# A change to a kernel

A Trainium2 kernel in Tile. Each change is traced through the code before it is run; then its result is given, and at the end why.

## The inputs

From the reference program:

~~~python
D_MODEL = 1024
BATCH = 1
SEQ = 1024
DEPTH = 2
N_META = 16
N_MIXERS = 2
N_A_LAYERS = (DEPTH + 1) // 2
N_B_LAYERS = DEPTH // 2
SC_WIDTH = 3
D_RNN = 1280
RG_BLOCKS = 10
RG_BLOCK_DIM = D_RNN // RG_BLOCKS
RG_CONV_WIDTH = 4
RG_C = 8.0
D_FF = 2816
FFN_CONV_WIDTH = 3
RMS_EPS = 1e-6
kernel_name = "hybrid_shortconv_rglru_convffn"
_first_inputs = setup_inputs
_narrow_inputs = setup_inputs
~~~

The reference program's inputs, by name, type and shape:

~~~text
x: float32 [1, 1024, 1024]
meta_tokens: float32 [16, 1024]
norm_mix_g: float32 [2, 1024]
norm_ffn_g: float32 [2, 1024]
final_norm_g: float32 [1024]
sc_w_in: float32 [1, 1024, 3072]
sc_conv_w: float32 [1, 3, 1024]
sc_w_out: float32 [1, 1024, 1024]
rg_w_in: float32 [1, 1024, 2560]
rg_conv_w: float32 [1, 4, 1280]
rg_conv_b: float32 [1, 1280]
rg_w_gate_a: float32 [1, 10, 128, 128]
rg_b_gate_a: float32 [1, 1280]
rg_w_gate_x: float32 [1, 10, 128, 128]
rg_b_gate_x: float32 [1, 1280]
rg_lambda: float32 [1, 1280]
rg_w_out: float32 [1, 1280, 1024]
ffn_w_up: float32 [2, 1024, 5632]
ffn_conv_w: float32 [2, 3, 5632]
ffn_w_down: float32 [2, 2816, 1024]
~~~

## The kernel

This version passes the check below.

~~~python
from contextlib import ExitStack
import concourse.bass as bass
import concourse.tile as tile
from concourse import mybir
from concourse._compat import with_exitstack
FP32 = mybir.dt.float32
F32R = mybir.dt.float32r
AF = mybir.ActivationFunctionType
ALU = mybir.AluOpType
ENG = mybir.EngineType
P = 128
D = 1024
KD = D // P
N_META = 16
SEQ = 1024
T = SEQ + N_META
D_RNN = 1280
NR = D_RNN // P
D_FF = 2816
NF = D_FF // P
EPS = 1e-6
ALL = (0, 260)
TAIL = (8, 258)
OUT = (N_META, 256)
ORDER = (1, 2, 6, 5, 7, 4, 3)
NJ = KD // 2
SC_GROUPS = (4, 4)
RG_GROUPS = (6, 4)
FF_GROUPS = ((9, 9, 4), (9, 10, 3))
LAST = ("ffn_w_down", 1, 2)
PIECE = 4
def sc_units():
    out = []
    for i in range(0, KD, 2):
        out += [("cv", i, KD + i, 2 * KD + i), ("cv", i + 1, KD + i + 1, 2 * KD + i + 1), ("b", i, i, i + 1)]
    return out
def rg_units():
    return [("rg", i, NR + i, i) for i in range(NR)]
def ff_units():
    return [("ff", i, i, NF + i) for i in range(NF)]
def unit_block(name, layer, m0, m1):
    tiles = []
    for odd, m in ((1, m0), (1, m1), (0, m1), (0, m0)):
        tiles += [(2 * j + odd, m) for j in range(NJ)]
    return (name, layer, tiles)
def unit_order(u0, n):
    out = [(u0, 1)]
    for u in range(u0, n):
        out += [(u, p) for p in (2, 6, 5, 7)]
        if u < n - 1:
            out.append((u + 1, 1))
        out += [(u, p) for p in (4, 3)]
    return out
def down_block(name, layer, groups, g):
    k0, n = sum(groups[:g]), groups[g]
    ks = range(k0, k0 + n)
    if (name, layer, g) == LAST:
        return (name, layer, [(k, m) for m in range(KD) for k in ks])
    return (name, layer, [(k, m + i) for m in range(0, KD, 2) for k in ks for i in range(2)])
def stages():
    return [
        ("sc_w_in", 0, sc_units(), "sc_w_out", SC_GROUPS),
        ("ffn_w_up", 0, ff_units(), "ffn_w_down", FF_GROUPS[0]),
        ("rg_w_in", 0, rg_units(), "rg_w_out", RG_GROUPS),
        ("ffn_w_up", 1, ff_units(), "ffn_w_down", FF_GROUPS[1]),
    ]
def plan():
    out = []
    for name, layer, units, down, groups in stages():
        out += [unit_block(name, layer, m0, m1) for _, _, m0, m1 in units]
        if name == "rg_w_in":
            out += [("gates", i, [None, None]) for i in range(NR)]
        for g in range(len(groups)):
            out.append(down_block(down, layer, groups, g))
    return out
def block_cols(b):
    return len(b[2]) * P
SMALL = {}
def _lay_out_small():
    at = 0
    for name, n in (
        ("g_mix0", KD), ("g_ffn0", KD), ("g_mix1", KD), ("g_ffn1", KD), ("g_fin", KD),
        ("sc_conv", 3 * KD), ("ff_conv0", 6 * NF), ("ff_conv1", 6 * NF), ("rg_conv", 4 * NR),
        ("rg_conv_b", NR), ("b_a", NR), ("b_x", NR), ("lam", NR),
    ):
        SMALL[name] = (at, n)
        at += n
    return at
N_SMALL = _lay_out_small()
@with_exitstack
def trunk_kernel(ctx: ExitStack, tc: tile.TileContext, xt: bass.AP, small: bass.AP, ws: bass.AP, out: bass.AP):
    nc = tc.nc
    keep = ctx.enter_context(tc.tile_pool(name="keep", bufs=1))
    wpool = ctx.enter_context(tc.tile_pool(name="wpool", bufs=2))
    xpool = ctx.enter_context(tc.tile_pool(name="xpool", bufs=28))
    rpool = ctx.enter_context(tc.tile_pool(name="rpool", bufs=9))
    dram = ctx.enter_context(tc.tile_pool(name="dram", bufs=1, space=bass.MemoryType.DRAM))
    psum = ctx.enter_context(tc.tile_pool(name="psum", bufs=4, space=bass.MemoryType.PSUM))
    ctx.enter_context(tc.manual_schedule(engines={ENG.PE}))
    def banks():
        return psum.tile([P, 2, 512], FP32, tag="ps", name="ps")
    def row(name, dtype=FP32):
        return rpool.tile([P, T], dtype, tag="row", name=name, padded_shape=[P, T + 4])
    def wide_row(name):
        return rpool.tile([P, T + 4], FP32, tag="row", name=name)
    def half(t, off, tok, s):
        a, n = tok
        return t[:, off + a:off + a + 4 * n].rearrange("p (b s n) -> p b s n", b=2, s=2)[:, :, s, :]
    def flat(t, n):
        return t[:, :2 * n].rearrange("p (b n) -> p b n", b=2)
    cv = keep.tile([P, N_SMALL], FP32, name="cv")
    nc.scalar.dma_start(cv, small)
    def col(name, i):
        at, n = SMALL[name]
        return cv[:, at + i:at + i + 1]
    ones = keep.tile([P, P], F32R, name="ones")
    nc.gpsimd.memset(ones.bitcast(FP32), 1.0 / D)
    eps = keep.tile([P, 1], FP32, name="eps")
    nc.gpsimd.memset(eps, EPS)
    rn = keep.tile([P, T], FP32, name="rn")
    sp8 = keep.tile([P, NR], FP32, name="sp8")
    nsp8 = keep.tile([P, NR], FP32, name="nsp8")
    def softplus_lam():
        with tc.tile_pool(name="lamp", bufs=1) as lp:
            at, n = SMALL["lam"]
            lam = cv[:, at:at + n]
            z = lp.tile([P, NR], FP32, name="z")
            w = lp.tile([P, NR], FP32, name="w")
            w2 = lp.tile([P, NR], FP32, name="w2")
            acc = lp.tile([P, NR], FP32, name="lacc")
            nc.vector.scalar_tensor_tensor(z, lam, -1.0, lam, op0=ALU.mult, op1=ALU.max)
            nc.scalar.activation(z, z, AF.Exp, scale=-1.0)
            nc.vector.tensor_scalar_add(w, z, 2.0)
            nc.vector.reciprocal(w, w)
            nc.vector.tensor_mul(w, w, z)
            nc.vector.tensor_mul(w2, w, w)
            nc.vector.tensor_scalar(acc, w2, 2.0 / 17.0, 2.0 / 15.0, op0=ALU.mult, op1=ALU.add)
            for d in (13.0, 11.0, 9.0, 7.0, 5.0, 3.0, 1.0):
                nc.vector.tensor_mul(acc, acc, w2)
                nc.vector.tensor_scalar_add(acc, acc, 2.0 / d)
            nc.vector.tensor_mul(acc, acc, w)
            nc.vector.tensor_scalar(w2, lam, -1.0, 0.0, op0=ALU.mult, op1=ALU.max)
            nc.vector.tensor_add(acc, acc, w2)
            nc.vector.tensor_scalar_mul(sp8, acc, 8.0)
            nc.vector.tensor_scalar_mul(nsp8, acc, -8.0)
    blocks = plan()
    offsets = [0]
    for b in blocks:
        offsets.append(offsets[-1] + P * block_cols(b))
    index = {}
    for q, b in enumerate(blocks):
        index.setdefault((b[0], b[1]), []).append(q)
    def block(q):
        return ws[offsets[q]:offsets[q + 1]].rearrange("(p n) -> p n", p=P)
    C = NJ * P
    def fetch(q, at, n):
        raw = wpool.tile([P, C], FP32, tag="wraw", name="wraw", bufs=5)
        nc.sync.dma_start(raw[:, :n], block(q)[:, at:at + n])
        return raw
    def split_weights(src, n):
        hi = wpool.tile([P, C], F32R, tag="whi", name="whi", bufs=6)
        lo = wpool.tile([P, C], F32R, tag="wlo", name="wlo", bufs=6)
        nc.scalar.copy(hi[:, :n], src)
        nc.vector.tensor_sub(lo[:, :n], src, hi[:, :n].bitcast(FP32))
        return hi, lo
    def staging(tag):
        return wpool.tile([P, T], FP32, tag=tag, name=tag, bufs=1)
    def plain_piece(q, at, n):
        state = {}
        def load():
            state["raw"] = fetch(q, at, n)
        return load, lambda: split_weights(state["raw"][:, :n], n)
    def raw_piece(q, at, n):
        state = {}
        def load():
            state["raw"] = wpool.tile([P, n], FP32, tag="wgate", name="wgate", bufs=2)
            nc.sync.dma_start(state["raw"], block(q)[:, at:at + n])
        return load, lambda: state["raw"]
    def unit_pieces(q):
        st = {}
        def load(p):
            if p == 1:
                st[11] = fetch(q, 3 * C, C)
                st["s13"] = staging("s13")
                nc.sync.dma_start(st["s13"][:, :2 * C], block(q)[:, 2 * C:4 * C])
                nc.gpsimd.dma_start(st["s13"][:, :2 * C], block(q)[:, C:3 * C], accum_op=ALU.add)
            elif p == 2:
                st[12] = fetch(q, 0, C)
            elif p == 4:
                st[22] = fetch(q, C, C)
        def make(p):
            if p == 6:
                s24 = st["s24"] = staging("s24")
                nc.vector.tensor_add(s24[:, :C], st["s13"][:, :C], st[11])
                nc.vector.tensor_add(s24[:, C:2 * C], s24[:, :C], st[12])
            src = {
                1: lambda: st[11], 2: lambda: st[12], 4: lambda: st[22],
                5: lambda: st["s13"][:, :C], 7: lambda: st["s13"][:, C:2 * C],
                6: lambda: st["s24"][:, :C], 3: lambda: st["s24"][:, C:2 * C],
            }[p]()
            return split_weights(src, C)
        return {p: (lambda p=p: load(p), lambda p=p: make(p)) for p in ORDER}
    program = []
    def step(pieces, fn):
        program.append((pieces, fn))
    def hook(fn):
        program.append((None, fn))
    def run():
        pieces = []
        for ps, _ in program:
            pieces += [p for p in ps or () if p not in pieces]
        made, state = {}, {"loaded": 0, "made": 0}
        def ahead(i, last):
            while state["loaded"] < min(max(i + 9, last + 1), len(pieces)):
                pieces[state["loaded"]][0]()
                state["loaded"] += 1
            while state["made"] < min(max(i + 6, last + 1), len(pieces)):
                p = pieces[state["made"]]
                made[p] = p[1]()
                state["made"] += 1
        for ps, fn in program:
            if ps is None:
                fn()
                continue
            if ps:
                at = [pieces.index(p) for p in ps]
                ahead(min(at), max(at))
            fn(*[made[p] for p in ps])
    def square(h, m, tok, engine, sq=None):
        a, e = tok[0], tok[0] + 4 * tok[1]
        if m == 0:
            nc.scalar.activation(rn[:, a:e], h[:, a:e], AF.Square)
            return
        sq = row("sq") if sq is None else sq
        nc.scalar.activation(sq[:, a:e], h[:, a:e], AF.Square)
        engine.tensor_add(rn[:, a:e], rn[:, a:e], sq[:, a:e])
    def temp(dtype=FP32):
        return wpool.tile([P, 2 * ALL[1]], dtype, tag="tt", name="tt", bufs=3)
    def add_norm(tok, after=None):
        a0, n = tok
        for b in range(2):
            parts = {}
            a = a0 + 2 * n * b
            def first(a=a, parts=parts):
                ah, al = temp(F32R), temp(F32R)
                nc.scalar.copy(ah[:, :2 * n], rn[:, a:a + 2 * n])
                nc.vector.tensor_sub(al[:, :2 * n], rn[:, a:a + 2 * n], ah[:, :2 * n].bitcast(FP32))
                parts["x"] = ah, al
            def second(a=a, parts=parts):
                ps = banks()
                for s in range(2):
                    for q, x in enumerate(parts["x"]):
                        nc.tensor.matmul(ps[:, s, :n], lhsT=ones, rhs=x[:, s * n:(s + 1) * n], start=(q == 0), stop=(q == 1))
                r = rn[:, a:a + 2 * n]
                nc.scalar.activation(r.rearrange("p (s n) -> p s n", s=2), ps[:, :, :n], AF.Sqrt, bias=eps)
                nc.vector.reciprocal(r, r)
                if after is not None:
                    after(a, a + 2 * n)
            hook(first)
            step((), second)
    X = {}
    def split_x(src, n):
        t = xpool.tile([P, 4 * ALL[1]], F32R, tag="x", name="x")
        hi, lo = t[:, :2 * n], t[:, 2 * ALL[1]:2 * ALL[1] + 2 * n]
        nc.scalar.copy(flat(hi, n), src)
        nc.vector.tensor_sub(flat(lo, n), src, flat(hi, n).bitcast(FP32))
        return hi, lo
    def quarters(h0, h1, tok):
        return [half(h, 0, tok, s) for h in (h0, h1) for s in range(2)]
    def plain_operands(j, h0, h1, tok, gain):
        a, n = tok
        for m, h in ((2 * j, h0), (2 * j + 1, h1)):
            nc.scalar.activation(h[:, a:a + 4 * n], h[:, a:a + 4 * n], AF.Copy, scale=col(gain, m))
        for p, b in zip((1, "12", 2, 3), quarters(h0, h1, tok)):
            X[p, j] = split_x(b, n)
    def sum_operands(j, h0, h1, tok):
        n = tok[1]
        b11, b12, b21, b22 = quarters(h0, h1, tok)
        t1, t2 = flat(temp(), n), flat(temp(), n)
        nc.vector.tensor_sub(t1, b11, b12)
        nc.vector.scalar_tensor_tensor(t2, t1, -1.0, b22, op0=ALU.mult, op1=ALU.subtract)
        X[6, j] = split_x(t2, n)
        X[5, j] = split_x(t1, n)
        t3 = flat(temp(), n)
        nc.vector.tensor_sub(t3, b22, b12)
        X[7, j] = split_x(t3, n)
        t4 = flat(temp(), n)
        nc.vector.scalar_tensor_tensor(t4, t2, -1.0, b21, op0=ALU.mult, op1=ALU.subtract)
        X[4, j] = split_x(t4, n)
    def up(name, layer, units, tok, n_plain, new_out, finish, between=lambda u: None, in_last=()):
        a, n = tok
        bank, outs = {}, {}
        qs = index[name, layer]
        def plain_unit(u, jobs, w):
            (a12l, a22l, a21l, a11l) = w
            rows_of = ((a11l, a12l), (a21l, a22l))
            for m, b, j in jobs:
                if j == 0:
                    bank[u, m, b] = banks()
                ps = bank[u, m, b]
                c, t = slice(j * P, (j + 1) * P), slice(b * n, (b + 1) * n)
                for s in range(2):
                    k = 0
                    for odd, (hi, lo) in enumerate(rows_of[m]):
                        xh, xl = X[((1, "12"), (2, 3))[odd][s], j]
                        for wt, x in ((hi, xh), (hi, xl), (lo, xh)):
                            nc.tensor.matmul(
                                ps[:, s, :n], lhsT=wt[:, c], rhs=x[:, t],
                                start=(j == 0 and k == 0), stop=(j == NJ - 1 and k == 5),
                            )
                            k += 1
                if j == NJ - 1:
                    with tc.high_priority():
                        if u not in outs:
                            outs[u] = [new_out(u, 0), new_out(u, 1)]
                        to, off = outs[u][m]
                        to = to[:, off + a + 2 * b * n:off + a + 2 * (b + 1) * n].rearrange("p (s n) -> p s n", s=2)
                        nc.scalar.activation(to, ps[:, :, :n], AF.Copy, scale=(1.0, -1.0)[m])
                        del bank[u, m, b]
        def product(u, p, w):
            which = {1: "a", 6: "a", 7: "a", 4: "a", 2: "b", 5: "c", 3: "c"}[p]
            first, last = p in (1, 2, 5), p in (4, 2, 3)
            if first:
                bank[u, which] = banks()
            ps = bank[u, which]
            hi, lo = w
            for j in range(NJ):
                c = slice(j * P, (j + 1) * P)
                xh, xl = X[p, j]
                for b in range(2):
                    t = slice(b * n, (b + 1) * n)
                    for r, (wt, x) in enumerate(((hi, xh), (hi, xl), (lo, xh))):
                        nc.tensor.matmul(
                            ps[:, b, :n], lhsT=wt[:, c], rhs=x[:, t],
                            start=(first and j == 0 and r == 0), stop=(last and j == NJ - 1 and r == 2),
                            skip_group_check=True,
                        )
            with tc.high_priority():
                take(u, p)
        def take(u, p):
            def quarter(m, s):
                t, off = outs[u][m]
                return half(t, off, tok, s)
            ga, gb, gc = (bank[u, k][:, :, :n] if (u, k) in bank else None for k in "abc")
            if p == 1:
                outs[u] = [new_out(u, 0)]
                nc.scalar.copy(quarter(0, 0), ga)
            elif p == 2:
                nc.vector.tensor_add(quarter(0, 0), gb, quarter(0, 0))
            elif p == 6:
                nc.scalar.copy(quarter(0, 1), ga)
            elif p == 7:
                outs[u].append(new_out(u, 1))
                nc.scalar.copy(quarter(1, 1), ga)
                nc.vector.tensor_add(quarter(1, 1), gc, quarter(1, 1))
            elif p == 4:
                nc.scalar.copy(quarter(1, 0), ga)
            elif p == 3:
                nc.vector.tensor_add(quarter(0, 1), gc, quarter(0, 1))
        def finish_unit(u):
            for k in "abc":
                bank.pop((u, k), None)
            finish(u, *(t for t, _ in outs.pop(u)))
        spots = [(m, b) for m in range(2) for b in range(2)]
        for u in range(n_plain):
            pieces = tuple(plain_piece(qs[u], c * C, C) for c in range(4))
            if u == 0:
                jobs = [(m, b, j) for j in range(NJ) for m, b in spots]
            else:
                jobs = [(m, b, j) for m, b in spots for j in range(NJ)]
            step(pieces, lambda *w, u=u, jobs=jobs: plain_unit(u, jobs, w))
        yield
        for u in range(n_plain):
            between(u)
            hook(lambda u=u: finish_unit(u))
        pieces = {u: unit_pieces(qs[u]) for u in range(n_plain, len(units))}
        calls = list(in_last)
        for u, p in unit_order(n_plain, len(units)):
            step((pieces[u][p],), lambda w, u=u, p=p: product(u, p, w))
            if u == len(units) - 1 and calls:
                hook(calls.pop(0))
            if p == 3:
                between(u)
                hook(lambda u=u: finish_unit(u))
        for c in calls:
            hook(c)
    def down(name, layer, groups, zd, tok, residual, ready, at=lambda g, m: None):
        a, n = tok
        e = a + 4 * n
        z, h = {}, {}
        starts = [sum(groups[:g]) for g in range(len(groups) + 1)]
        def bring(k):
            s = staging(("s13", "s24")[k % 2])
            nc.gpsimd.dma_start(s[:, a:e], zd[k][:, a:e])
            hi = xpool.tile([P, 4 * ALL[1]], F32R, tag="x", name="zh")
            lo = xpool.tile([P, 4 * ALL[1]], F32R, tag="x", name="zl")
            nc.scalar.copy(hi[:, a:e], s[:, a:e])
            nc.vector.tensor_sub(lo[:, a:e], s[:, a:e], hi[:, a:e].bitcast(FP32))
            z[k] = hi, lo
        def bring_some(ks):
            return lambda: [bring(k) for k in ks]
        def get_rows(ms):
            for m in ms:
                h[m] = row("h")
                nc.sync.dma_start(h[m][:, a:e], residual(m)[:, a:e])
        def products(ps, w, g, c):
            t = slice(a + c * n, a + (c + 1) * n)
            for i, (hi, lo, at_) in enumerate(w):
                zh, zl = z[starts[g] + i]
                k = slice(at_ * P, (at_ + 1) * P)
                for r, (wt, x) in enumerate(((hi, zh), (hi, zl), (lo, zh))):
                    nc.tensor.matmul(ps, lhsT=wt[:, k], rhs=x[:, t], start=(i == 0 and r == 0), stop=(i == len(w) - 1 and r == 2))
        ps_of = {}
        def pair(g, m, c, w):
            k1 = groups[g]
            for i in range(c, min(c + 2, k1)):
                zh, zl = z[starts[g] + i]
                for r in range(2):
                    k = slice((2 * (i - c) + r) * P, (2 * (i - c) + r + 1) * P)
                    for b in range(2):
                        if i == 0:
                            ps_of[r, b] = banks()
                        ps = ps_of[r, b]
                        for s in range(2):
                            t = slice(a + (2 * b + s) * n, a + (2 * b + s + 1) * n)
                            for q, (wt, x) in enumerate(((0, zh), (0, zl), (1, zh))):
                                nc.tensor.matmul(
                                    ps[:, s, :n], lhsT=w[wt][:, k], rhs=x[:, t],
                                    start=(i == 0 and q == 0), stop=(i == k1 - 1 and q == 2),
                                )
                        if i == k1 - 1:
                            t = h[m + r][:, a + 2 * b * n:a + 2 * (b + 1) * n].rearrange("p (s n) -> p s n", s=2)
                            with tc.high_priority():
                                nc.vector.tensor_add(t, ps[:, :, :n], t)
                    if i == k1 - 1 and g == len(groups) - 1:
                        ready(m + r, h)
        def last_in_chunks(g, *parts):
            k = groups[g]
            w = [(hi, lo, c) for hi, lo in parts for c in range(PIECE)]
            end = None
            for c in range(4):
                t = slice(a + c * n, a + (c + 1) * n)
                for m in range(KD):
                    if m == 4 and c:
                        end()
                    ps = banks()
                    products(ps[:, 0, :n], w[m * k:(m + 1) * k], g, c)
                    with tc.high_priority():
                        nc.vector.tensor_add(h[m][:, t], ps[:, 0, :n], h[m][:, t])
                    end = ready(m, h, c, t) or end
            end()
        def steps():
            hook(lambda: get_rows(range(2)))
            for g, k in enumerate(groups):
                q = index[name, layer][g]
                if (name, layer, g) == LAST:
                    step(tuple(plain_piece(q, c * C, C) for c in range(k * KD // PIECE)), lambda *w, g=g: last_in_chunks(g, *w))
                    break
                new = list(range(starts[g + 1], starts[g + 2])) if g + 1 < len(groups) else []
                for m in range(0, KD, 2):
                    if g == 0 and m + 2 < KD:
                        hook(lambda m=m: get_rows([m + 2, m + 3]))
                    if m == 2:
                        hook(bring_some(new[:14 - k]))
                        new = new[14 - k:]
                    for c in range(0, k, 2):
                        w = min(2, k - c) * 2 * P
                        step((plain_piece(q, (m * k + 2 * c) * P, w),), lambda w, g=g, m=m, c=c: pair(g, m, c, w))
                        if m == KD - 2:
                            hook(bring_some(new[:2]))
                            new = new[2:]
                    if m == KD - 2:
                        hook(bring_some(new))
                    at(g, m)
        first = list(range(groups[0]))
        return steps, [bring_some(first[i:i + 2]) for i in range(0, len(first), 2)]
    def conv(t, cin, off, wname, at, taps, a, e):
        for k in range(taps - 2, -1, -1):
            s = off - (taps - 1) + k
            nc.vector.scalar_tensor_tensor(
                t[:, a:e], cin[:, a + s:e + s], col(wname, at + k), t[:, a:e], op0=ALU.mult, op1=ALU.add
            )
    def spilled(name, n):
        return [dram.tile([P, T], FP32, name=f"{name}{i}") for i in range(n)]
    def next_operands(hd, tok, gain):
        a, e = tok[0], tok[0] + 4 * tok[1]
        def ready(m, h):
            nc.sync.dma_start(hd[m][:, a:e], h[m][:, a:e])
            square(h[m], m, tok, nc.vector if m >= KD - 2 else nc.gpsimd)
            j = m // 2
            if m % 2:
                plain_operands(j, h[m - 1], h[m], tok, gain)
            if m in (1, 3):
                sum_operands(j, h[m - 1], h[m], tok)
            if m == KD - 1:
                for j in (NJ - 2, NJ - 1):
                    sum_operands(j, h[2 * j], h[2 * j + 1], tok)
        return ready
    rn2 = {}
    def first_operands():
        h = {}
        for m in range(KD):
            h[m] = row("h")
            nc.sync.dma_start(h[m], xt[:, m, :])
            square(h[m], m, ALL, nc.vector, staging(("s13", "s24")[m % 2]))
            if m % 2:
                plain_operands(m // 2, h[m - 1], h[m], ALL, "g_mix0")
        for j in range(NJ):
            sum_operands(j, h[2 * j], h[2 * j + 1], ALL)
    def sc_out(u, m):
        if sc_units()[u][0] == "b" or m == 0:
            return row("c"), 0
        t = wide_row("cin")
        nc.gpsimd.memset(t[:, :2], 0.0)
        return t, 2
    zd0 = spilled("zsc", KD)
    us = {}
    def sc_finish(u, t0, t1):
        kind, i = sc_units()[u][:2]
        if kind == "cv":
            c, cin = t0, t1[:, 2:T + 2]
            nc.vector.scalar_tensor_tensor(cin, c, -1.0, cin, op0=ALU.mult, op1=ALU.mult)
            nc.vector.tensor_mul(cin, cin, rn2[0])
            nc.scalar.activation(c, cin, AF.Copy, scale=col("sc_conv", 3 * i + 2))
            conv(c, t1, 2, "sc_conv", 3 * i, 3, 0, T)
            nc.vector.tensor_mul(c, c, rn)
            us[i] = c
            return
        for k, (t, sign) in enumerate(((t0, 1.0), (t1, -1.0))):
            nc.vector.scalar_tensor_tensor(t, t, sign, us.pop(i + k), op0=ALU.mult, op1=ALU.mult)
            nc.sync.dma_start(zd0[i + k], t)
    def square_rn(a, e):
        if not rn2:
            rn2[0] = row("rn2")
        nc.vector.tensor_mul(rn2[0][:, a:e], rn[:, a:e], rn[:, a:e])
    hd = [spilled(f"h{i}_", KD) for i in range(3)]
    def mixer_then(up_args, norm, down_args, extra=None, at=None):
        steps, brings = down(*down_args, **({"at": at} if at else {}))
        gen = up(*up_args, **dict(extra or {}, in_last=brings))
        next(gen)
        add_norm(*norm)
        for _ in gen:
            pass
        steps()
    hook(first_operands)
    mixer_then(
        ("sc_w_in", 0, sc_units(), ALL, 2, sc_out, sc_finish), (ALL, square_rn),
        ("sc_w_out", 0, SC_GROUPS, zd0, ALL, lambda m: xt[:, m, :], next_operands(hd[0], ALL, "g_ffn0")),
    )
    def ffn(layer, tok, otok, src, ready):
        zd = spilled(f"zff{layer}_", NF)
        wconv = f"ff_conv{layer}"
        a, e = tok[0], T
        oa = otok[0]
        def new_out(u, m):
            t = wide_row("cin")
            if a == 0:
                nc.gpsimd.memset(t[:, :2], 0.0)
            return t, 2
        def finish(u, g, v):
            ts = []
            for part, (cin, sign) in enumerate(((g, 1.0), (v, -1.0))):
                c = cin[:, a + 2:e + 2]
                nc.vector.scalar_tensor_tensor(c, c, sign, rn[:, a:e], op0=ALU.mult, op1=ALU.mult)
                at = 3 * (part * NF + u)
                t = row("t")
                nc.scalar.activation(t[:, oa:], cin[:, oa + 2:e + 2], AF.Copy, scale=col(wconv, at + 2))
                conv(t, cin, 2, wconv, at, 3, oa, e)
                if part == 0:
                    nc.scalar.activation(t[:, oa:], t[:, oa:], AF.Silu)
                ts.append(t)
            tg, tv = ts
            nc.vector.tensor_mul(tv[:, oa:], tv[:, oa:], tg[:, oa:])
            nc.sync.dma_start(zd[u][:, oa:], tv[:, oa:])
        mixer_then(
            ("ffn_w_up", layer, ff_units(), tok, 1, new_out, finish), (tok,),
            ("ffn_w_down", layer, FF_GROUPS[layer], zd, otok, lambda m: src[m], ready),
        )
    hook(softplus_lam)
    ffn(0, ALL, ALL, hd[0], next_operands(hd[1], ALL, "g_mix1"))
    zd1 = spilled("zrg", NR)
    rg = {}
    gate_pieces = [raw_piece(q, 0, 2 * P) for layer in range(NR) for q in index["gates", layer]]
    def rg_out(u, m):
        if m:
            return row("g"), 0
        t = wide_row("cin")
        nc.gpsimd.memset(t[:, :3], 0.0)
        return t, 3
    def rg_finish(i, cin, g):
        r = cin[:, 3:T + 3]
        nc.vector.tensor_mul(r, r, rn)
        u = row("u")
        nc.scalar.activation(u, r, AF.Identity, scale=col("rg_conv", 4 * i + 3), bias=col("rg_conv_b", i))
        conv(u, cin, 3, "rg_conv", 4 * i, 4, 0, T)
        nc.vector.scalar_tensor_tensor(g, g, -1.0, rn, op0=ALU.mult, op1=ALU.mult)
        rg[i] = u, g
    def gates(i, w):
        u, g = rg.pop(i)
        n = ALL[1]
        ra, ix, th = row("ra"), row("ix"), row("th")
        for q, (bias, got) in enumerate((("b_a", ra), ("b_x", ix))):
            c = slice(q * P, (q + 1) * P)
            for b in range(2):
                ps = banks()
                for s in range(2):
                    t = slice((2 * b + s) * n, (2 * b + s + 1) * n)
                    nc.tensor.matmul(ps[:, s, :n], lhsT=w[:, c], rhs=u[:, t], start=True, stop=True)
                t = got[:, 2 * b * n:2 * (b + 1) * n].rearrange("p (s n) -> p s n", s=2)
                with tc.high_priority():
                    nc.scalar.activation(t, ps[:, :, :n], AF.Sigmoid, bias=col(bias, i))
        nc.gpsimd.tensor_mul(ix, ix, u)
        nc.scalar.activation(th, ra, AF.Tanh, scale=sp8[:, i:i + 1])
        nc.scalar.activation(ra, ra, AF.Exp, scale=nsp8[:, i:i + 1])
        nc.scalar.activation(u, ra, AF.Square)
        nc.vector.scalar_tensor_tensor(th, u, 1.0, th, op0=ALU.add, op1=ALU.mult)
        nc.scalar.activation(th, th, AF.Sqrt)
        a = TAIL[0]
        nc.scalar.activation(g[:, a:], g[:, a:], AF.Gelu_apprx_tanh)
        nc.vector.tensor_mul(ix, ix, th)
        nc.vector.tensor_tensor_scan(th, ra, ix, 0.0, op0=ALU.mult, op1=ALU.add)
        nc.vector.tensor_mul(g[:, a:], th[:, a:], g[:, a:])
        nc.sync.dma_start(zd1[i][:, a:], g[:, a:])
    def add_gates(i):
        step((gate_pieces[i],), lambda w: gates(i, w))
    mixer_then(
        ("rg_w_in", 0, rg_units(), ALL, 1, rg_out, rg_finish), (ALL,),
        ("rg_w_out", 0, RG_GROUPS, zd1, TAIL, lambda m: hd[1][m], next_operands(hd[2], TAIL, "g_ffn1")),
        extra={"between": lambda u: add_gates(u - 1) if u else None},
        at=lambda g, m: add_gates(NR - 1) if (g, m) == (0, 0) else None,
    )
    def give_out(m, h, t):
        nc.vector.scalar_tensor_tensor(h[m][:, t], h[m][:, t], col("g_fin", m), rn[:, t], op0=ALU.mult, op1=ALU.mult)
        nc.sync.dma_start(out[:, m, t.start - N_META:t.stop - N_META], h[m][:, t])
    def last_ready(m, h, c, t):
        n = t.stop - t.start
        if m == 0:
            nc.scalar.activation(rn[:, t], h[m][:, t], AF.Square)
        else:
            sq = wpool.tile([P, 2 * ALL[1]], FP32, tag="tt", name="sq", bufs=3)
            nc.scalar.activation(sq[:, :n], h[m][:, t], AF.Square)
            (nc.vector if c == 3 else nc.gpsimd).tensor_add(rn[:, t], rn[:, t], sq[:, :n])
        if m < KD - 1:
            return None
        def end():
            ps = banks()
            nc.tensor.matmul(ps[:, 0, :n], lhsT=ones.bitcast(FP32), rhs=rn[:, t], start=True, stop=True)
            nc.scalar.activation(rn[:, t], ps[:, 0, :n], AF.Sqrt, bias=eps)
            nc.vector.reciprocal(rn[:, t], rn[:, t])
            for m in range(KD):
                give_out(m, h, t)
        return end
    ffn(1, TAIL, OUT, hd[2], last_ready)
    run()
def _by_channel(v):
    import numpy as _np
    v = _np.asarray(v)
    rows = v.reshape(-1, v.shape[-1] // P, P)
    return rows.transpose(2, 1, 0).reshape(P, -1)
def _block(inputs, b):
    import numpy as _np
    if b[0] == "gates":
        both = [inputs["rg_w_gate_a"][0, b[1]], inputs["rg_w_gate_x"][0, b[1]]]
        return _np.concatenate(both, axis=1)
    name, layer, tiles = b
    w = inputs[name][layer]
    return _np.concatenate([w[k * P:(k + 1) * P, m * P:(m + 1) * P] for k, m in tiles], axis=1)
def kernel(**inputs):
    import numpy as _np
    import concourse.bacc as _bacc
    from concourse.bass_utils import run_bass_kernel_spmd as _run
    inputs = {k: _np.asarray(v) for k, v in inputs.items()}
    tokens = _np.concatenate([inputs["meta_tokens"], inputs["x"][0]], axis=0)
    xt = _np.ascontiguousarray(tokens.T.reshape(KD, P, T).transpose(1, 0, 2))
    parts = {
        "g_mix0": inputs["norm_mix_g"][0], "g_ffn0": inputs["norm_ffn_g"][0],
        "g_mix1": inputs["norm_mix_g"][1], "g_ffn1": inputs["norm_ffn_g"][1],
        "g_fin": inputs["final_norm_g"], "sc_conv": inputs["sc_conv_w"][0],
        "ff_conv0": inputs["ffn_conv_w"][0], "ff_conv1": inputs["ffn_conv_w"][1],
        "rg_conv": inputs["rg_conv_w"][0], "rg_conv_b": inputs["rg_conv_b"][0],
        "b_a": inputs["rg_b_gate_a"][0], "b_x": inputs["rg_b_gate_x"][0], "lam": inputs["rg_lambda"][0],
    }
    small = _np.ascontiguousarray(_np.concatenate([_by_channel(parts[n]) for n in SMALL], axis=1))
    ws = _np.concatenate([_block(inputs, b).reshape(-1) for b in plan()])
    arrays = {"in_xt": xt, "in_small": small, "in_ws": ws}
    nc = _bacc.Bacc("TRN2", target_bir_lowering=False, num_devices=1)
    args = [nc.dram_tensor(n, a.shape, mybir.dt.from_np(a.dtype), kind="ExternalInput").ap() for n, a in arrays.items()]
    args.append(nc.dram_tensor("out_0", (P, KD, SEQ), FP32, kind="ExternalOutput").ap())
    with tile.TileContext(nc) as tc:
        trunk_kernel(tc, *args)
    r = _run(nc, [arrays], core_ids=[0])
    got = r.results[0]["out_0"]
    return _np.ascontiguousarray(got.transpose(2, 1, 0).reshape(1, SEQ, D))
~~~

## The check

Each version is built for the chip and then run in the instruction-level simulator with its race detector on. The run must end, and the outputs must be finite and agree with the reference within bounds. A version can fail by a data race, a semaphore race, a deadlock, NaN or inf, wrong values, a read of memory that it has not written, or a refusal by the build. The simulator fills memory that was never written with NaN and refuses most reads of bytes that still belong to an earlier tile. Tile gives a tile its slot at its first write; tiles of one tag take their slots in the order in which the code first writes them, while other ready work may be reordered; a deadlock over slots is found when the kernel is built.

## Change 1, to the kernel above

~~~diff
--- before.py
+++ after.py
@@ -27,6 +27,7 @@
 SC_GROUPS = (4, 4)
 RG_GROUPS = (6, 4)
 FF_GROUPS = ((9, 9, 4), (9, 10, 3))
+PLAIN = {("sc_w_in", 0): 2, ("ffn_w_up", 0): 1, ("rg_w_in", 0): 1, ("ffn_w_up", 1): 1}
 LAST = ("ffn_w_down", 1, 2)
 PIECE = 4
 def sc_units():
@@ -38,11 +39,11 @@
     return [("rg", i, NR + i, i) for i in range(NR)]
 def ff_units():
     return [("ff", i, i, NF + i) for i in range(NF)]
-def unit_block(name, layer, m0, m1):
-    tiles = []
-    for odd, m in ((1, m0), (1, m1), (0, m1), (0, m0)):
-        tiles += [(2 * j + odd, m) for j in range(NJ)]
-    return (name, layer, tiles)
+def unit_block(name, layer, m0, m1, plain):
+    quads = [[(2 * j + 1, m0), (2 * j + 1, m1), (2 * j, m1), (2 * j, m0)] for j in range(NJ)]
+    if plain:
+        return (name, layer, [t for q in quads for t in q])
+    return (name, layer, [q[i] for i in range(4) for q in quads])
 def unit_order(u0, n):
     out = [(u0, 1)]
     for u in range(u0, n):
@@ -59,15 +60,15 @@
     return (name, layer, [(k, m + i) for m in range(0, KD, 2) for k in ks for i in range(2)])
 def stages():
     return [
-        ("sc_w_in", 0, sc_units(), "sc_w_out", SC_GROUPS),
-        ("ffn_w_up", 0, ff_units(), "ffn_w_down", FF_GROUPS[0]),
-        ("rg_w_in", 0, rg_units(), "rg_w_out", RG_GROUPS),
-        ("ffn_w_up", 1, ff_units(), "ffn_w_down", FF_GROUPS[1]),
+        ("sc_w_in", 0, sc_units(), PLAIN["sc_w_in", 0], "sc_w_out", SC_GROUPS),
+        ("ffn_w_up", 0, ff_units(), PLAIN["ffn_w_up", 0], "ffn_w_down", FF_GROUPS[0]),
+        ("rg_w_in", 0, rg_units(), PLAIN["rg_w_in", 0], "rg_w_out", RG_GROUPS),
+        ("ffn_w_up", 1, ff_units(), PLAIN["ffn_w_up", 1], "ffn_w_down", FF_GROUPS[1]),
     ]
 def plan():
     out = []
-    for name, layer, units, down, groups in stages():
-        out += [unit_block(name, layer, m0, m1) for _, _, m0, m1 in units]
+    for name, layer, units, n_plain, down, groups in stages():
+        out += [unit_block(name, layer, m0, m1, u < n_plain) for u, (_, _, m0, m1) in enumerate(units)]
         if name == "rg_w_in":
             out += [("gates", i, [None, None]) for i in range(NR)]
         for g in range(len(groups)):
@@ -210,21 +211,21 @@
         for ps, _ in program:
             pieces += [p for p in ps or () if p not in pieces]
         made, state = {}, {"loaded": 0, "made": 0}
-        def ahead(i, last):
-            while state["loaded"] < min(max(i + 9, last + 1), len(pieces)):
+        def ahead(i, last, loads=9, makes=6):
+            while state["loaded"] < min(max(i + loads, last + 1), len(pieces)):
                 pieces[state["loaded"]][0]()
                 state["loaded"] += 1
-            while state["made"] < min(max(i + 6, last + 1), len(pieces)):
+            while state["made"] < min(max(i + makes, last + 1), len(pieces)):
                 p = pieces[state["made"]]
                 made[p] = p[1]()
                 state["made"] += 1
-        for ps, fn in program:
+        for q, (ps, fn) in enumerate(program):
             if ps is None:
                 fn()
                 continue
             if ps:
                 at = [pieces.index(p) for p in ps]
-                ahead(min(at), max(at))
+                ahead(min(at), max(at), *((3, 2) if min(at) < NJ - 1 else ()))
             fn(*[made[p] for p in ps])
     def square(h, m, tok, engine, sq=None):
         a, e = tok[0], tok[0] + 4 * tok[1]
@@ -268,11 +269,17 @@
     def quarters(h0, h1, tok):
         return [half(h, 0, tok, s) for h in (h0, h1) for s in range(2)]
     def plain_operands(j, h0, h1, tok, gain):
-        a, n = tok
+        n = tok[1]
+        for i, (p, b) in enumerate(zip((1, "12", 2, 3), quarters(h0, h1, tok))):
+            g = col(gain, 2 * j + i // 2)
+            t = xpool.tile([P, 4 * ALL[1]], F32R, tag="x", name="x")
+            hi, lo = X[p, j] = t[:, :2 * n], t[:, 2 * ALL[1]:2 * ALL[1] + 2 * n]
+            nc.scalar.activation(flat(hi, n), b, AF.Copy, scale=g)
+            nc.vector.scalar_tensor_tensor(flat(lo, n), b, g, flat(hi, n).bitcast(FP32), op0=ALU.mult, op1=ALU.subtract)
+    def apply_gain(j, h0, h1, tok, gain):
+        a, e = tok[0], tok[0] + 4 * tok[1]
         for m, h in ((2 * j, h0), (2 * j + 1, h1)):
-            nc.scalar.activation(h[:, a:a + 4 * n], h[:, a:a + 4 * n], AF.Copy, scale=col(gain, m))
-        for p, b in zip((1, "12", 2, 3), quarters(h0, h1, tok)):
-            X[p, j] = split_x(b, n)
+            nc.scalar.activation(h[:, a:e], h[:, a:e], AF.Copy, scale=col(gain, m))
     def sum_operands(j, h0, h1, tok):
         n = tok[1]
         b11, b12, b21, b22 = quarters(h0, h1, tok)
@@ -287,25 +294,25 @@
         t4 = flat(temp(), n)
         nc.vector.scalar_tensor_tensor(t4, t2, -1.0, b21, op0=ALU.mult, op1=ALU.subtract)
         X[4, j] = split_x(t4, n)
-    def up(name, layer, units, tok, n_plain, new_out, finish, between=lambda u: None, in_last=()):
+    def up(name, layer, units, tok, n_plain, new_out, finish, between=lambda u: None, in_last=(), before_pair=lambda j: None, after_plain=lambda: None):
         a, n = tok
         bank, outs = {}, {}
         qs = index[name, layer]
-        def plain_unit(u, jobs, w):
-            (a12l, a22l, a21l, a11l) = w
-            rows_of = ((a11l, a12l), (a21l, a22l))
-            for m, b, j in jobs:
+        def plain_unit(u, j, w):
+            for m, b in ((0, 0), (0, 1), (1, 0), (1, 1)):
                 if j == 0:
                     bank[u, m, b] = banks()
                 ps = bank[u, m, b]
-                c, t = slice(j * P, (j + 1) * P), slice(b * n, (b + 1) * n)
+                t = slice(b * n, (b + 1) * n)
                 for s in range(2):
                     k = 0
-                    for odd, (hi, lo) in enumerate(rows_of[m]):
+                    for odd in range(2):
+                        c = ((3, 0), (2, 1))[m][odd]
+                        hi, lo = (x[:, c * P:(c + 1) * P] for x in w)
                         xh, xl = X[((1, "12"), (2, 3))[odd][s], j]
                         for wt, x in ((hi, xh), (hi, xl), (lo, xh)):
                             nc.tensor.matmul(
-                                ps[:, s, :n], lhsT=wt[:, c], rhs=x[:, t],
+                                ps[:, s, :n], lhsT=wt, rhs=x[:, t],
                                 start=(j == 0 and k == 0), stop=(j == NJ - 1 and k == 5),
                             )
                             k += 1
@@ -361,24 +368,24 @@
             for k in "abc":
                 bank.pop((u, k), None)
             finish(u, *(t for t, _ in outs.pop(u)))
-        spots = [(m, b) for m in range(2) for b in range(2)]
         for u in range(n_plain):
-            pieces = tuple(plain_piece(qs[u], c * C, C) for c in range(4))
+            for j in range(NJ):
+                if u == 0:
+                    hook(lambda j=j: before_pair(j))
+                step((plain_piece(qs[u], j * C, C),), lambda w, u=u, j=j: plain_unit(u, j, w))
             if u == 0:
-                jobs = [(m, b, j) for j in range(NJ) for m, b in spots]
-            else:
-                jobs = [(m, b, j) for m, b in spots for j in range(NJ)]
-            step(pieces, lambda *w, u=u, jobs=jobs: plain_unit(u, jobs, w))
-        yield
-        for u in range(n_plain):
-            between(u)
-            hook(lambda u=u: finish_unit(u))
+                hook(after_plain)
         pieces = {u: unit_pieces(qs[u]) for u in range(n_plain, len(units))}
         calls = list(in_last)
         for u, p in unit_order(n_plain, len(units)):
             step((pieces[u][p],), lambda w, u=u, p=p: product(u, p, w))
             if u == len(units) - 1 and calls:
                 hook(calls.pop(0))
+            if (u, p) == (n_plain, 6):
+                yield
+                for v in range(n_plain):
+                    between(v)
+                    hook(lambda v=v: finish_unit(v))
             if p == 3:
                 between(u)
                 hook(lambda u=u: finish_unit(u))
@@ -399,10 +406,6 @@
             z[k] = hi, lo
         def bring_some(ks):
             return lambda: [bring(k) for k in ks]
-        def get_rows(ms):
-            for m in ms:
-                h[m] = row("h")
-                nc.sync.dma_start(h[m][:, a:e], residual(m)[:, a:e])
         def products(ps, w, g, c):
             t = slice(a + c * n, a + (c + 1) * n)
             for i, (hi, lo, at_) in enumerate(w):
@@ -420,6 +423,8 @@
                     for b in range(2):
                         if i == 0:
                             ps_of[r, b] = banks()
+                        if i == k1 - 1 and g == b == 0:
+                            h[m + r] = row("h")
                         ps = ps_of[r, b]
                         for s in range(2):
                             t = slice(a + (2 * b + s) * n, a + (2 * b + s + 1) * n)
@@ -431,7 +436,12 @@
                         if i == k1 - 1:
                             t = h[m + r][:, a + 2 * b * n:a + 2 * (b + 1) * n].rearrange("p (s n) -> p s n", s=2)
                             with tc.high_priority():
-                                nc.vector.tensor_add(t, ps[:, :, :n], t)
+                                if g:
+                                    nc.vector.tensor_add(t, ps[:, :, :n], t)
+                                else:
+                                    nc.scalar.copy(t, ps[:, :, :n])
+                    if i == k1 - 1 and g == 0:
+                        nc.gpsimd.dma_start(h[m + r][:, a:e], residual(m + r)[:, a:e], accum_op=ALU.add)
                     if i == k1 - 1 and g == len(groups) - 1:
                         ready(m + r, h)
         def last_in_chunks(g, *parts):
@@ -450,7 +460,6 @@
                     end = ready(m, h, c, t) or end
             end()
         def steps():
-            hook(lambda: get_rows(range(2)))
             for g, k in enumerate(groups):
                 q = index[name, layer][g]
                 if (name, layer, g) == LAST:
@@ -458,8 +467,6 @@
                     break
                 new = list(range(starts[g + 1], starts[g + 2])) if g + 1 < len(groups) else []
                 for m in range(0, KD, 2):
-                    if g == 0 and m + 2 < KD:
-                        hook(lambda m=m: get_rows([m + 2, m + 3]))
                     if m == 2:
                         hook(bring_some(new[:14 - k]))
                         new = new[14 - k:]
@@ -486,27 +493,36 @@
         a, e = tok[0], tok[0] + 4 * tok[1]
         def ready(m, h):
             nc.sync.dma_start(hd[m][:, a:e], h[m][:, a:e])
+            j = m // 2
+            pair = (j, h[m - 1], h[m], tok) if m % 2 else None
+            if m == KD - 1:
+                plain_operands(*pair, gain)
             square(h[m], m, tok, nc.vector if m >= KD - 2 else nc.gpsimd)
-            j = m // 2
-            if m % 2:
-                plain_operands(j, h[m - 1], h[m], tok, gain)
+            if m % 2 and m < KD - 1:
+                plain_operands(*pair, gain)
             if m in (1, 3):
-                sum_operands(j, h[m - 1], h[m], tok)
+                apply_gain(*pair, gain)
+                sum_operands(*pair)
             if m == KD - 1:
                 for j in (NJ - 2, NJ - 1):
-                    sum_operands(j, h[2 * j], h[2 * j + 1], tok)
+                    pair = j, h[2 * j], h[2 * j + 1], tok
+                    apply_gain(*pair, gain)
+                    sum_operands(*pair)
         return ready
     rn2 = {}
-    def first_operands():
-        h = {}
-        for m in range(KD):
-            h[m] = row("h")
-            nc.sync.dma_start(h[m], xt[:, m, :])
-            square(h[m], m, ALL, nc.vector, staging(("s13", "s24")[m % 2]))
-            if m % 2:
-                plain_operands(m // 2, h[m - 1], h[m], ALL, "g_mix0")
+    h0 = {}
+    def first_operands(j):
+        for m in range(2 * j, 2 * j + 2):
+            h0[m] = row("h")
+            nc.sync.dma_start(h0[m], xt[:, m, :])
+        plain_operands(j, h0[2 * j], h0[2 * j + 1], ALL, "g_mix0")
+    def first_rest():
         for j in range(NJ):
-            sum_operands(j, h[2 * j], h[2 * j + 1], ALL)
+            pair = j, h0[2 * j], h0[2 * j + 1], ALL
+            for m in range(2 * j, 2 * j + 2):
+                square(h0[m], m, ALL, nc.vector, staging(("s13", "s24")[m % 2]))
+            apply_gain(*pair, "g_mix0")
+            sum_operands(*pair)
     def sc_out(u, m):
         if sc_units()[u][0] == "b" or m == 0:
             return row("c"), 0
@@ -542,10 +558,10 @@
         for _ in gen:
             pass
         steps()
-    hook(first_operands)
     mixer_then(
         ("sc_w_in", 0, sc_units(), ALL, 2, sc_out, sc_finish), (ALL, square_rn),
         ("sc_w_out", 0, SC_GROUPS, zd0, ALL, lambda m: xt[:, m, :], next_operands(hd[0], ALL, "g_ffn0")),
+        extra={"before_pair": first_operands, "after_plain": first_rest},
     )
     def ffn(layer, tok, otok, src, ready):
         zd = spilled(f"zff{layer}_", NF)
~~~

### Trace

1. The hunks in order.
- `PLAIN` is a new constant: 2, 1, 1, 1.
- `unit_block` takes a flag. Plain blocks store four tiles per j, others keep the four-run layout.
- `stages`/`plan` pass `n_plain`.
- `run`: `ahead` takes `loads`, `makes`; `(3, 2)` applies while `min(at) < NJ - 1`.
- `plain_operands` applies the gain while splitting (tag `x`); `apply_gain` scales the rows in place.
- `up`/`plain_unit`: one step per (u, j); new hooks `before_pair`, `after_plain`; the `yield` moves behind (n_plain, 6).
- `down`: `get_rows` goes; rows `h` are written by a PSUM copy and the residual comes by an accumulating DMA.
- `next_operands` is reordered; `first_operands(j)` and `first_rest` replace one hook; tags `row`, `x`, `s13`, `s24`, buffer `rn`.

2. Does the new weight layout match its reader? For one j the block holds (2j+1,m0), (2j+1,m1), (2j,m1), (2j,m0) at columns 0 to 3. `c = ((3, 0), (2, 1))[m][odd]` gives, for m=0, odd=0, tile 3 = (2j,m0), and for odd=1 tile 0 = (2j+1,m0). For m=1 it gives (2j,m1) and (2j+1,m1). These equal the former a11, a12, a21, a22. The piece `j * C` with C = 512 is exactly those four tiles. `PLAIN` agrees with the 2, 1, 1, 1 passed in `mixer_then`. The layout is consistent.

3. Is `plain_operands` legal and right? ACT writes `hi` = b·g rounded to F32R, with g a [P,1] scale. VectorE computes b·g − hi with one scalar and two SBUF tensors, all starting at partition 0. Hence `h` must be unscaled when it runs; `apply_gain` follows in every caller, before `sum_operands`. The values hold.

4. The `down` accumulate: for g == 0, `nc.scalar.copy(t, ps...)` writes both halves b = 0, 1, covering a to e, and then `nc.gpsimd.dma_start(h[m + r]..., accum_op=ALU.add)` adds the residual. The Trainium skill ties accumulating DMA to the GpSimd queue, which is used. The copies precede it through tracked dependencies, and group 1's `tensor_add` follows it the same way. It closes.

5. Rows at the start: 8 `h0` rows of 9 slots. Unit 0 (kind cv) first writes `cin` by memset (slot 9), then `c`, the tenth, which needs `h0[0]` released. Its last readers are in `first_rest`, j=0. Could that block? It needs X tiles 17 to 20 of 28, which are free, so the question turns on the squares' staging.

6. Numbering of pieces: unit 0 is 0 to 3, unit 1 is 4 to 7, then `unit_order(2, n)` gives 8 = (2,1), 9 = (2,2), 10 = (2,6), 11 = (2,5), 12 = (2,7). The program runs before_pair(0), step 0, ..., before_pair(3), step 3, `after_plain` = `first_rest`, step 4.
- Step 0: loads < 3, makes < 2.
- Step 2: loads < 5, makes < 4.
- Step 3: `min(at) < NJ - 1` is 3 < 3, false, so the defaults hold: loads < 12, makes < 9.

Thus step 3 traces load 8 before `first_rest`. That load runs `st["s13"] = staging("s13")` and `nc.sync.dma_start(st["s13"][:, :2 * C], ...)`. Tag s13 has bufs=1.

7. Who uses s13 and s24 next? `first_rest` calls `square(h0[m], m, ALL, nc.vector, staging(("s13", "s24")[m % 2]))`. m=0 returns before writing its staging tile. m=2, 4, 6 write s13; m=1, 3, 5, 7 write s24. The order of first writes is therefore:
- s13: unit 2's weights, then m=2, m=4, m=6.
- s24: m=1, m=3, m=5, m=7, then unit 2's `st["s24"]`, made by piece 10. Step 3 makes only through 8, and piece 10 comes at step 5 (makes < 11), after `first_rest`.

8. Can m=2 obtain s13? Its slot needs unit 2's tile released, so all that tile's readers must be done. One is in `make(6)`: `nc.vector.tensor_add(s24[:, :C], st["s13"][:, :C], st[11])`. Its output is unit 2's s24, which is first written after m=7's s24 tile and needs that one released. The m=7 tile is released after `engine.tensor_add(rn..., rn..., sq...)` for m=7. That add reads `rn` as m=6's add left it, and so back to m=2's add, each reading and rewriting `rn`. The m=2 add reads the `sq` that waits for s13.

The circle is: square m=2 → release of unit 2's s13 → make(6) → s24 after m=7 → add m=7 → add m=2 → square m=2.

9. Does anything loosen it? Reordering of ready work cannot help, since every link is either a data dependency or the first-write order within a tag with one slot. Engine choice does not matter. Making load 8 later than m=2's square would contradict the tag's order. In the former code `first_operands` was the first hook, so all seven squares preceded any weight load into s13; that ordering is gone. The row wait of step 5 is not needed for the cycle: j=0 can finish (m=1 finds s24 free), and the stop comes at j=1.

10. The remaining places. X needs 32 tiles for 28 slots; the last four wait for the "12" operands, freed by unit 1's matmuls, whose own rows need only j=0 and j=1. Without step 8 this would resolve. The moved `yield` puts `add_norm` after (2,6), with bank tile a held and two more requested, one for each b of `add_norm`, within 4.

11. Forecast: the one-slot staging cycle on s13 and s24 is certain on every schedule and is met when slots are allotted, during the build. No earlier refusal shows in the new operands, and no wrong value was found. A deadlock over slots is expected.

Verdict before the run: it deadlocks (chance of passing: 5 in 100).

### Result

The version deadlocked.

~~~text
DeadlockException: Deadlock detected!
Tile s13_522 (needed by I-523, InstActivation from kernel.py::236) is waiting for a slot of tag 's13' (without tag= or offset=, a tile's tag is its name) of pool 'wpool' (bufs=1); all of that tag's slots are held by s13_415.
Tile s24_553 (needed by I-554, InstActivation from kernel.py::236) is waiting for a slot of tag 's24' (without tag= or offset=, a tile's tag is its name) of pool 'wpool' (bufs=1); all of that tag's slots are held by s24_525.
Tile wraw_993 (needed by I-994, InstDMACopy from kernel.py::159) is waiting for a slot of tag 'wraw' (without tag= or offset=, a tile's tag is its name) of pool 'wpool' (bufs=5); all of that tag's slots are held by wraw_413, wraw_418, wraw_662, wraw_722, wraw_835.
Tile wgate_13097 (needed by I-13098, InstDMACopy from kernel.py::178) is waiting for a slot of tag 'wgate' (without tag= or offset=, a tile's tag is its name) of pool 'wpool' (bufs=2); all of that tag's slots are held by wgate_12557, wgate_12837.
Tile c_792 (needed by I-795, InstActivation from kernel.py::325) is waiting for a slot of tag 'row' of pool 'rpool' (bufs=9); all of that tag's slots are held by c_452, cin_453, cin_793, h_251, h_253, h_321, h_323, h_391, h_393.
If the tiles on a line above must be live at the same time, raise bufs= for their tag or give some of them another tag.
  line 705, in kernel: with tile.TileContext(nc) as tc:
~~~

## Trying a fix

Steps 6 to 8 found it. `s13_415`, unit 2's weights, holds the slot that `s13_522` (square m=2) needs; `s24_525` (m=3) holds what `s24_553` (m=5) needs. A repair must trace load 8 after `first_rest`; the window limit should therefore also cover step 3.

~~~diff
--- before.py
+++ after.py
@@ -226,5 +226,5 @@
             if ps:
                 at = [pieces.index(p) for p in ps]
-                ahead(min(at), max(at), *((3, 2) if min(at) < NJ - 1 else ()))
+                ahead(min(at), max(at), *((3, 2) if min(at) < NJ else ()))
             fn(*[made[p] for p in ps])
     def square(h, m, tok, engine, sq=None):
~~~

Step 3 now loads below 6 and makes below 5. Load 8 comes at step 4, behind every square, so both staging chains open. The remaining risk is the 32 `x` tiles over 28 slots: the last four wait for the "12" operands, which unit 1 frees once j=0 has released a row for unit 0's results. The moved norm and the accumulating residual DMA have not run yet and may hide another fault. Chance of passing: 83 in 100.

The patched version passed the check.

The pass confirms that the staging cycle is gone and that the 32 `x` tiles, the moved norm and the residual's accumulating DMA build and run together; it tests no hunk alone, and the patched version was not run on a chip. The patch cures the fault for the check. It gives up step 3's wider window: loads 6 to 11 and makes 5 to 8 now come after `first_rest`. The printed lines show no second place to mend. The word "must" in the try is too strong: staging tiles of another tag for the squares would break this circle too, given room in SBUF, but that was not run.

## Why change 1 failed

The deciding rule is that a slot of a one-slot tag is granted by the order of first writes. It comes from the code's `bufs=1` in `staging` and from what the check says of Tile. A load traced ahead of a hook therefore takes the slot ahead of it, even if its own release depends on what that hook writes later. Before the change `first_operands` was the first hook, with all its squares ahead of every load.

On a chip. The build stops while the instructions are being ordered, so no program exists and nothing reaches a chip.

The trace in hindsight. Steps 6 to 8 decided it, and the message's s13 and s24 lines confirm them.

Step 10 says of the operands: "X needs 32 tiles for 28 slots; the last four wait for the "12" operands, freed by unit 1's matmuls". The keys are (1, "12", 2, 3, 6, 5, 7, 4) for four j, 32 tiles, and "12" is the one plain key without a later product. The words "whose own rows need only j=0 and j=1" stand too: unit 1's `cin` and `c` are the eleventh and twelfth rows of a tag with nine slots, so by then three h0 rows must be released, both of j=0 and one of j=1. The message's row line agrees: cin_793 has its slot, and c_792 waits while six h rows are held.

The first result left the moved `yield` untested; the patched version contains it and passed.

To carry over. Where loads run ahead of a hook that shares a tag with them, evaluate the prefetch window at the last step before the hook. List for each shared tag the order of first writes that the loads and the hook produce, and see that no tile holding a slot needs, for its release, work that waits for that slot.
